# A change to a kernel

A Trainium2 kernel in Tile. Each change is traced through the code before it is run; then its result is given, and at the end why.

## The inputs

From the reference program:

~~~python
D_MODEL = 1024
BATCH = 1
SEQ = 512
DEPTH = 2
N_MIXERS = 2
HEAD_DIM = 64
N_MIX_HEADS = 12
N_MEM_HEADS = 4
MEM_LEN = 256
D_MIX = N_MIX_HEADS * HEAD_DIM
D_MEM = N_MEM_HEADS * HEAD_DIM
D_CAT = D_MIX + D_MEM
D_FF = -(-8 * D_MODEL // (3 * 256)) * 256
N_REL_BUCKETS = 32
REL_MAX_EXACT = 16
REL_MAX_DIST = 2048
Q_BLOCK = 128
NSA_KV_HEADS = 2
NSA_GROUP = N_MIX_HEADS // NSA_KV_HEADS
CMP_LEN = 32
CMP_STRIDE = 16
CMP_HIDDEN = 256
SEL_BLOCK = 64
N_SEL = 16
WINDOW = 512
N_BRANCH = 3
FORCE_BONUS = 1e4
NSA_IN = D_MIX + 6 * NSA_KV_HEADS * HEAD_DIM + N_MIX_HEADS * N_BRANCH + D_MEM
Q_LORA = 256
KV_LORA = 128
IDX_HEADS = 8
IDX_DIM = 64
DSA_TOPK = 256
DSA_IN = Q_LORA + KV_LORA + IDX_DIM + IDX_HEADS + D_MEM
N_NSA_LAYERS = (DEPTH + 1) // 2
N_DSA_LAYERS = DEPTH // 2
NEG = -1e30
EPS = 1e-6
kernel_name = 'hybrid_nsa_dsa_memory_trunk'
~~~

The reference program's inputs, by name, type and shape:

~~~text
x: float32 [1, 512, 1024]
mem: float32 [1, 256, 1024]
rel_bias: float32 [32, 12]
norm_mix: float32 [2, 1024]
norm_ffn: float32 [2, 1024]
norm_mem: float32 [2, 1024]
w_mem_kv: float32 [2, 1024, 512]
w_out: float32 [2, 1024, 1024]
ffn_gate: float32 [2, 1024, 2816]
ffn_up: float32 [2, 1024, 2816]
ffn_down: float32 [2, 2816, 1024]
nsa_w_in: float32 [1, 1024, 1828]
nsa_gate_b: float32 [1, 36]
nsa_cmp_pos_k: float32 [1, 32, 64]
nsa_cmp_pos_v: float32 [1, 32, 64]
nsa_cmp_k_w1: float32 [1, 2048, 256]
nsa_cmp_k_b1: float32 [1, 256]
nsa_cmp_k_w2: float32 [1, 256, 64]
nsa_cmp_k_b2: float32 [1, 64]
nsa_cmp_v_w1: float32 [1, 2048, 256]
nsa_cmp_v_b1: float32 [1, 256]
nsa_cmp_v_w2: float32 [1, 256, 64]
nsa_cmp_v_b2: float32 [1, 64]
dsa_w_in: float32 [1, 1024, 712]
dsa_q_norm: float32 [1, 256]
dsa_kv_norm: float32 [1, 128]
dsa_w_q_up: float32 [1, 256, 768]
dsa_w_uk: float32 [1, 128, 12, 64]
dsa_w_uv: float32 [1, 128, 12, 64]
dsa_w_q_idx: float32 [1, 256, 512]
dsa_kidx_norm: float32 [1, 64]
norm_final: float32 [1024]
~~~

## The kernel

This version passes the check below. Parts that the changes do not touch are left out, as marked.

~~~python
import math
from contextlib import ExitStack
import concourse.bass as bass
import concourse.tile as tile
from concourse import mybir
from concourse._compat import with_exitstack
F32 = mybir.dt.float32
F32R = mybir.dt.float32r
AF = mybir.ActivationFunctionType
OP = mybir.AluOpType
AX = mybir.AxisListType
PSUM = bass.MemoryType.PSUM
T, D, NT, KD = 512, 1024, 4, 8
H, DH, NMEM, MEML = 12, 64, 4, 256
DFF = 2816
NEG = -1e30
EPS = 1e-6
NB, MAXD, EXACT = 32, 2048, 16
RW = 640
SW = 512
CW = 912
NCMP, CL, CS, CHID = 31, 32, 16, 256
# ... lines 23 to 29 stand in the diff
PTM = 100000
SBE = 2
PTE = 2
TKO = (1,2,3)
SB0 = 4
SB1 = 3
PT0 = 3
PT1 = 2
OT = 2
BANKS = dict(s=2, t=3, o=2, f=1)
# ... lines 40 to 43 left out
PP0 = ("s","t","oo","fot","st")
PH0 = ("s","t","o","f","st")
PF = ("sst","","","t","t","o","f")
LAG = 3
# ... lines 48 to 54 left out
PT = ("st","t","","fst","o")
# ... lines 56 to 59 left out
PRE_ = (0,0,0,1)
# ... lines 61 to 84 left out
def _pool(tc, **k):
    return tc.tile_pool(**({} if 'space' in k else dict(reuse_waits='tile')), **k)
@with_exitstack
def tile_trunk(ctx: ExitStack, tc: tile.TileContext, A, out):
    nc = tc.nc
    dve, act, pool, pe, dma = nc.vector, nc.scalar, nc.gpsimd, nc.tensor, nc.sync.dma_start
    const = ctx.enter_context(_pool(tc, name="const", bufs=1))
    big = ctx.enter_context(_pool(tc, name="big", bufs=1))
    dram = ctx.enter_context(_pool(tc, name="dram", bufs=1, space=bass.MemoryType.DRAM))
    uid = [0]
    WP = {}
    def weights(wb, rb=2, over=False):
# ... lines 97 to 102 left out
        WP.update(es=es, w=wb, r=rb, p=es.enter_context(tc.tile_pool(name=nm("wp"), bufs=1, side="right", reuse_waits="tile")))
    HS = {}
    def hslots(fp, order):
        HS.update(fp=fp, order=order, n=0)
    def hslot(dt=F32R):
        tag = HS["order"][HS["n"] % len(HS["order"])]
        HS["n"] += 1
        where = HS["fp"] if tag == "hx" else WP["h"]
        return where.tile([128, 1024], dt, name=nm("hh"), tag=tag, bufs=2)
    class Two:
        def __init__(self, a, b):
            self.t = a, b
        def __getitem__(self, at):
            p, k, n = at
            if isinstance(k, slice):
                return self.t[k.start // 4][p, 0:k.stop - k.start, n]
            return self.t[k // 4][p, k % 4, n]
    class Lent:
        def __init__(self, own, lent):
            self.own, self.lent = own, lent
        def tile(self, shape, dt, name=None, tag=None, bufs=1):
            if tag in self.lent:
                where, tag, bufs = self.lent[tag]
                return where.tile(shape, dt, name=name, tag=tag, bufs=bufs)
            return self.own.tile(shape, dt, name=name, tag=tag, bufs=bufs)
    def nm(s):
        uid[0] += 1
        return f"{s}_{uid[0]}"
    def f(ap):
        return ap.bitcast(F32)
    def small(shape, tag, bufs=4):
        return const.tile(shape, F32, name=nm(tag), tag=tag, bufs=bufs)
    ident = const.tile([128, 128], F32, name="ident")
    pool.iota(ident, pattern=[[1, 128]], base=0, channel_multiplier=-1, allow_small_or_imprecise_dtypes=True)
    dve.tensor_scalar(ident, ident, 0.0, None, op0=OP.is_equal)
# ... lines 138 to 145 left out
    def bank(role):
        tags = PS[role]
        PS[role] = tags[1:] + tags[:1]
        return psum.tile([128, 512], F32, name=nm(role), tag=tags[0], bufs=BANKS[tags[0]])
    def phase(s, t, o, f, x, X="", Z=""):
        PS.update(s=s, t=t, o=o, f=f, x=x, X=X, Z=Z)
    def bcast_rows(src, n, dst):
        dma(dst, bass.AP(tensor=src.tensor, offset=src.offset, ap=[[0, dst.shape[0]], [1, n]]))
    def gain(src, where, bufs=1):
        g = where.tile([128, D], F32, name=nm("g"), tag="g", bufs=bufs)
        bcast_rows(src, D, g)
        return g
    def row_rstd(src, scr):
        ss = small([128, 1], "ss")
        act.activation(scr, src, AF.Square, accum_out=ss)
        r = small([128, 1], "rstd")
        pool.tensor_scalar(r, ss, 1.0 / D, EPS, op0=OP.mult, op1=OP.add)
        pool.tensor_tensor(r, r, mhalf[:, 0:1], op=OP.pow)
        return r
    def norm_steps(g, np_, use, by_pool, use_half=None):
        part = {}
        def pre(t):
            sq = np_.tile([128, 512], F32, name=nm("sq"), tag="sq", bufs=1)
# ... lines 169 to 172 left out
        def after(t):
            xn = np_.tile([128, D], F32, name=nm("xn"), tag="xn", bufs=2)
            s1 = small([128, 1], "ss2")
# ... lines 176 to 193 left out
    def scale_row(src, r, g, dst, by_pool=(0, 0)):
        for j in range(2):
            scale_half(src, r, g, dst, j, by_pool[j])
    def split(src, hi, lo):
        act.copy(hi, src)
        dve.tensor_sub(lo, src, f(hi))
    def to_T(src, hi, lo, t):
        for k0 in (0, 4):
            p = bank("x")
            for k in range(4):
                pe.transpose(p[:, k * 128:(k + 1) * 128], src[:, (k0 + k) * 128:(k0 + k + 1) * 128], ident)
            q = slice(t * 128, (t + 1) * 128)
            split(p.rearrange("p (k q) -> p k q", k=4), hi[:, k0:k0 + 4, q], lo[:, k0:k0 + 4, q])
    def split_pool(src, hi, lo):
        pool.tensor_scalar(hi, src, 1.0, 0.0, op0=OP.mult, op1=OP.add)
        pool.tensor_sub(lo, src, f(hi))
    def split_ap(src, hi, lo):
        act.copy(hi, src)
        pool.tensor_sub(lo, src, f(hi))
    ENG = split, split_ap, split_pool
    def wpieces(rv, by_col, eng=split):
        a, b = rv.shape[1], rv.shape[2]
        out_ = []
        if by_col:
            cuts = [(slice(None), slice(c, min(b, c + 128))) for c in range(0, b, 128)]
        else:
            st = max(1, 1024 // b)
            cuts = [(slice(c, min(a, c + st)), slice(None)) for c in range(0, a, st)]
        for ca, cb in cuts:
            v = rv[:, ca, cb]
            m = v.shape[1] * v.shape[2]
            hi, lo = [WP["p"].tile([128, 1024], F32R, name=nm(x), tag=x, bufs=WP["w"])
                      for x in ("whi", "wlo")]
            h, l = [x[:, :m].rearrange("p (a b) -> p a b", b=v.shape[2]) for x in (hi, lo)]
            eng(v, h, l)
# ... lines 229 to 238 stand in the diff
        dma(rv, src)
        return wpieces(rv, by_col, eng)
    def mm3(o, ah, al, bh, bl, start, stop):
        pe.matmul(o, ah, bh, start=start, stop=False)
        pe.matmul(o, ah, bl, start=False, stop=False)
        pe.matmul(o, al, bh, start=False, stop=stop)
    def proj_T(xh, xl, nk, W, n, evac, N=512, tag="f", eng=split, where=None):
        step = min(512, 1024 // nk // 128 * 128)
        for c0 in range(0, n, step):
            cn = min(step, n - c0)
            ws = wsplit(W[:, c0:c0 + cn].rearrange("(k p) c -> p k c", p=128), True, where, eng=eng)
            for m, (wh, wl) in enumerate(ws):
                o = bank(tag)[:, :N]
                for k in range(nk):
                    mm3(o, wh[:, k], wl[:, k], xh[:, k, :N], xl[:, k, :N], k == 0, k == nk - 1)
                evac(c0 // 128 + m, o)
    def proj_tok(xh, xl, nk, load, n, evac, step, nt=NT, tag="f"):
        ks = []
        for k0 in range(0, nk, step):
            ks += [(wh[:, j, :], wl[:, j, :]) for wh, wl in load(k0, min(step, nk - k0)) for j in range(wh.shape[1])]
        for t in range(nt):
            s = slice(t * 128, (t + 1) * 128)
            o = bank(tag)[:, :n]
            for k, (wh, wl) in enumerate(ks):
                mm3(o, xh[:, k, s], xl[:, k, s], wh, wl, k == 0, k == nk - 1)
            evac(t, o)
    def rows(W, where=None, eng=split):
        return lambda k0, kn: wsplit(W[k0 * 128:(k0 + kn) * 128, :].rearrange("(k p) c -> p k c", p=128), False,
                                     where, eng=eng)
# ... lines 268 to 273 left out
    def dup_hl(p, hi, lo):
        for s in (slice(0, 64), slice(64, 128)):
            act.copy(hi[s], p)
            dve.tensor_sub(lo[s], p, f(hi[s]))
    scrd = dram.tile([H, RW], F32, name="relrow")
    skd = dram.tile([H, 128, SW], F32, name="relskew")
    def build_rows(rp):
        rb = rp.tile([NB, H], F32, name="rb")
        dma(rb, A["rel_bias"])
# ... lines 283 to 294 left out
        pool.iota(pc, pattern=[[0, 1]], base=0, channel_multiplier=1, allow_small_or_imprecise_dtypes=True)
        dve.tensor_scalar(bk, bk, pc, None, op0=OP.is_equal)
        p = bank("o")
        pe.matmul(p[:H], rb, bk, start=True, stop=True)
        row = rp.tile([H, RW], F32, name="row")
        dve.memset(row[:, T:], NEG)
        dve.tensor_copy(row[:, :T], p[:H])
        dma(scrd, row)
    def build_skew():
        a = scrd[:]
# ... lines 305 to 315 stand in the diff
        def ek(m, p):
            for s in range(2):
                dup_hl(p[s * 64:(s + 1) * 64], kmh[:, 2 * m + s, :], kml[:, 2 * m + s, :])
        proj_T(mt[0], mt[1], KD, W[:, 0:256], 256, ek, N=MEML, eng=ENG[MWK[i][0]], where=where)
        def ev(t, p):
            v = p.rearrange("p (h d) -> p h d", h=NMEM)
            if f32:
                act.copy(vm[:, t], v)
                return
            act.copy(vm[t][:, :, 0:64], v)
            dve.tensor_sub(vm[t][:, :, 64:128], v, f(vm[t][:, :, 0:64]))
        proj_tok(mt[0], mt[1], KD, rows(W[:, 256:512], where, ENG[MWK[i][1]]), 256, ev, 4, nt=2)
    def o_evac(o, odd, st, work, dsth, dstl, n, bufs=1):
        s = slice(64, 128) if odd else slice(0, 64)
        if not odd:
            st["tmp"] = work.tile([128, n], F32, name=nm("otmp"), tag="otmp", bufs=bufs)
            st["cf"] = work.tile([128, n], F32, name=nm("ocat"), tag="ocat", bufs=bufs)
        act.copy(st["tmp"][s], o[64:128, :n])
        dve.tensor_add(st["cf"][s], o[0:64, :n], st["tmp"][s])
        if odd:
            split(st["cf"], dsth, dstl)
    def pt_piece(work, blocks, bufs, by_pool=False, wide=4):
        p = bank("t")
        n = len(blocks)
        for j, b in enumerate(blocks):
            pe.transpose(p[:, j * 128:(j + 1) * 128], b, ident)
        w = 128 * (wide or n)
        hi = work.tile([128, w], F32R, name=nm("pth"), tag="pth", bufs=bufs)
        lo = work.tile([128, w], F32R, name=nm("ptl"), tag="ptl", bufs=bufs)
# ... lines 345 to 367 left out
    def mem_attend(qm, kv, work, dst, f32=False):
        kmh, kml, vm = kv
        for pr in range(2):
            for hp in range(2):
# ... lines 372 to 394 left out
                st = {}
# ... lines 396 to 417 left out
    def head_attend(nb, pr, q, kh, kl, v, M, fac, neg, identr, o, started, work, sbb, ptb, wide=4, rows_=None):
# ... lines 419 to 427 left out
        for j in range(2):
# ... lines 429 to 435 left out
            for brs, rh, rl in groups:
                p = bank("s")
                wd = n * len(brs)
                pv = p[:, :wd]
# ... lines 440 to 484 left out
    def out_units(stage, W, cat, mcat, res, eng=split_pool, pre=None, after=None, between=None, catA=None, where=None):
        def load(half):
            ws = []
            for k in stage[::2]:
                src = W[k * 128:(k + 2) * 128, half * 512:(half + 1) * 512]
                ws += wsplit(src.rearrange("(k p) c -> p k c", p=128), False, eng=eng)
            return [(wh[:, j, :], wl[:, j, :]) for wh, wl in ws for j in range(wh.shape[1])]
        def one(half, t, ks):
            s = slice(t * 128, (t + 1) * 128)
            cs = slice(half * 512, (half + 1) * 512)
            o = bank("f")
            for j, k in enumerate(stage):
                xh, xl = [(mcat[x][:, k - 6, s] if mcat and k >= 6 else
                           catA[x][:, k, s] if catA and k < 2 else cat[x][:, k, s]) for x in range(2)]
                mm3(o, xh, xl, ks[j][0], ks[j][1], j == 0, j == len(stage) - 1)
            if where:
                c = where.tile([128, 512], F32, name=nm("rad"), tag="rad", bufs=RAB)
                act.copy(c, o)
                pool.tensor_add(res[t][:, cs], c, res[t][:, cs])
            else:
                dve.tensor_add(res[t][:, cs], o, res[t][:, cs])
        if after is None:
            for half in range(2):
                ks = load(half)
                for t in range(NT):
                    one(half, t, ks)
                    yield
        else:
            both = [load(half) for half in range(2)]
            between()
            for t in range(NT):
                one(0, t, both[0])
                pre(t)
                one(1, t, both[1])
                after(t)
# ... lines 520 to 692 stand in the diff
        for _ in g:
            pass
    rs_slot = big.tile([128, NT, D], F32, name="res", tag="res")
    res = [rs_slot[:, t, :] for t in range(NT)]
    kvd = [dram.tile([128, n], F32, name=f"kv1{j}") for j, n in enumerate((1024, 1024, 512))]
    with ExitStack() as L0:
        weights(WB0)
        phase(*PP0)
        W0 = A["nsa_w_in"][0]
        lp = L0.enter_context(_pool(tc, name="l0", bufs=1))
# ... lines 703 to 707 left out
        gates = lp.tile([128, NT, 36], F32, name="gates")
        C = lp.tile([128, 3, NT, 4, 32], F32, name="C")
        pool.memset(C, NEG)
        xh = big.tile([128, KD, T], F32R, name="xh0", tag="xh")
        xl = big.tile([128, KD, T], F32R, name="xl0", tag="xl")
        def p_q(m):
            proj_T(xh, xl, KD, W0[:, m * 128:(m + 1) * 128], 128,
                   lambda _, p: stack_hl(p, 0.125, [qs[2 * m], qs[2 * m + 1]]), eng=ENG[PQE[m]])
        with ExitStack() as MA:
            mp = MA.enter_context(_pool(tc, name="ma", bufs=1))
            kv0 = [mp.tile([128, NMEM, MEML], F32R, name=n) for n in ("kmh", "kml")]
            kv0.append([mp.tile([128, NMEM, 128], F32R, name=f"vm{t}") for t in range(2)])
            with _pool(tc, name="st", bufs=1) as sp:
                xm, rs = [], []
# ... lines 722 to 726 left out
                    scr = sp.tile([128, D], F32, name=nm("xn"), tag="xn", bufs=2)
# ... lines 728 to 734 left out
                for t in range(NT):
                    xn = sp.tile([128, D], F32, name=nm("xn"), tag="xn", bufs=2)
# ... lines 737 to 753 left out
            def e_raw(m, p):
                for g in range(2):
                    for par in range(2):
                        src = p[g * 64:(g + 1) * 64, :].rearrange("p (u j a) -> p a j u", a=2, j=8)[:, par]
# ... lines 758 to 763 left out
            proj_T(xh, xl, KD, W0[:, 1572:1828], 256, lambda m, p: stack_hl(p, 0.125, qm[2 * m:2 * m + 2]),
                   eng=ENG[PRE_[1]])
# ... lines 766 to 875 left out
            def cbias(c):
                for h in range(4 * c, 4 * c + 4):
# ... lines 878 to 880 left out
                    for x in range(NT):
                        n = (T - 1 - 31 - 128 * x) // 16 + 1
                        src = bass.AP(tensor=a.tensor, offset=a.offset + 31 + 128 * x, ap=[a.ap[0], [16, n]])
# ... lines 884 to 892 left out
            drain(ma)
        lq = L0.enter_context(_pool(tc, name="lq", bufs=1))
        qs.update({h: lq.tile([128, T], F32R, name=f"qs{h}") for h in range(4, H)})
# ... lines 896 to 936 left out
        with _pool(tc, name="work0", bufs=1) as work:
            units = iter(())
            stages = ST0
            st = [{}, {}]
            for h in range(H):
                g = h // 6
                steps1(ORDH[h])
                if h == 4:
                    cat = [big.tile([128, KD, T], F32R, name=f"cat0{x}", tag=n) for x, n in enumerate(("xh", "xl"))]
                if h in stages:
                    drain(units)
                    units = out_units(stages[h], A["w_out"][0], cat, mcat, res, catA=catA)
                M = lp.tile([128, T], F32, name=nm("M"), tag="M", bufs=2)
                skew(M, h, T)
                for pr in range(2):
                    c = slice(pr * 256, (pr + 1) * 256)
                    o = bank("o")[:, :256]
# ... lines 954 to 963 left out
                    o_evac(o, h % 2, st[pr], work, *[(catA if h < 4 else cat)[x][:, h // 2, c] for x in range(2)], 256, OT)
                    next(units, None)
            drain(units)
    W1_ = A["dsa_w_in"][0]
    keep = ctx.enter_context(_pool(tc, name="keep", bufs=1))
    wi = keep.tile([128, NT, 8], F32, name="wi")
    sco = {1: keep.tile([128, 256], F32, name="sco1")}
    with ExitStack() as F:
        ng = F.enter_context(_pool(tc, name="npf0", bufs=1))
# ... lines 973 to 979 stand in the diff
            gu0.append(gu_load(0, fp, 0))
        X, to_X = x_halves(fp)
        phase(*PL0)
        drain(out_units(STL0, A["w_out"][0], cat, None, res, split,
                        *norm_steps(gain(A["norm_ffn"][0], np_), np_, to_X, NSP), before_ffn))
        phase(*PF)
# ... lines 986 to 992 stand in the diff
            b = big.tile([128, 4096], F32R, name="s1fl", tag="fl")
            cqh, cql = [b[:, j * 1024:(j + 1) * 1024].rearrange("p (a q) -> p a q", a=2) for j in range(2)]
            ckh, ckl, kih, kil = [b[:, 2048 + j * T:2048 + (j + 1) * T] for j in range(4)]
            LA["lat"] = cqh, cql, ckh, ckl, kih, kil
            cn2, gq, rl2 = [ip.tile([128, n], F32, name=f"in1{x}", tag=x) for n, x in ((1024, "a"), (1024, "b"), (512, "c"))]
            scr = gq[:, 512:768]
            bcast_rows(A["dsa_q_norm"][0], 256, gq[:, 0:256])
            bcast_rows(A["dsa_kv_norm"][0], 128, gq[:, 256:384])
            bcast_rows(A["dsa_kidx_norm"][0], 64, gq[:, 384:448])
            secs = [(0, 256), (256, 128), (384, 64)]
            def e_in(t, p):
                ss = small([128, 3], "ss3")
                for j, (a, n) in enumerate(secs):
                    act.activation(scr[:, :n], p[:, a:a + n], AF.Square, scale=float(n) ** -0.5, accum_out=ss[:, j:j + 1])
                r = small([128, 3], "rstd3")
                pool.tensor_scalar(r, ss, 1.0, EPS, op0=OP.mult, op1=OP.add)
                pool.tensor_tensor(r, r, mhalf[:, 0:3], op=OP.pow)
                cn = cn2[:, t % 2 * 512:(t % 2 + 1) * 512]
                for j, (a, n) in enumerate(secs):
                    k = 2 if j == 2 else 1
                    dve.scalar_tensor_tensor(cn[:, a:a + k * n].rearrange("p (k n) -> p k n", k=k),
                                             p[:, None, a:a + n].to_broadcast([128, k, n]), r[:, j:j + 1],
                                             gq[:, None, a:a + n].to_broadcast([128, k, n]), op0=OP.mult, op1=OP.mult)
                dve.tensor_scalar(wi[:, t, :], p[:, 448:456], 8.0 ** -0.5 * 64.0 ** -0.5, None, op0=OP.mult)
                p2 = bank("t")
                for j in (3, 0, 1, 2):
                    pe.transpose(p2[:, j * 128:(j + 1) * 128], cn[:, j * 128:(j + 1) * 128], ident)
                q = slice(t * 128, (t + 1) * 128)
                split(p2[:, 384:512], kih[:, q], kil[:, q])
                split(p2[:, 0:256].rearrange("p (a q) -> p a q", a=2), cqh[:, :, q], cql[:, :, q])
                split(p2[:, 256:384], ckh[:, q], ckl[:, q])
            hl_ = big.tile([128, 8, T], F32R, name="qi", tag="fh")
            qi = [hl_[:, h, :] for h in range(8)]
            LA["qi"] = qi
            def scores(i, by_pool, where=None):
                n = (i + 1) * 128
                for h in range(8):
                    o = bank("s")[:, :n]
# ... lines 1031 to 1033 left out
                    if where is None:
                        rl = rl2[:, h % 2 * 256:(h % 2 + 1) * 256]
                    else:
                        rl = where.tile([128, T], F32, name=nm("rl"), tag="rl", bufs=RL)
                    act.activation(rl[:, :n], o, AF.Relu)
                    w = wi[:, i, h:h + 1]
                    if by_pool:
                        d = sco[i] if h == 0 else rl[:, :n]
                        pool.tensor_scalar(d, rl[:, :n], w, 0.0, op0=OP.mult, op1=OP.add)
                        if h:
                            pool.tensor_add(sco[i], sco[i], rl[:, :n])
                    elif h == 0:
                        dve.tensor_scalar(sco[i], rl[:, :n], w, None, op0=OP.mult)
                    else:
                        dve.scalar_tensor_tensor(sco[i], rl[:, :n], w, sco[i], op0=OP.mult, op1=OP.add)
# ... lines 1049 to 1068 stand in the diff
                o = bank("f")[:, :456]
                for k, (wh, wl) in enumerate(ks):
                    mm3(o, xh[:, k, s], xl[:, k, s], wh, wl, k == 0, k == KD - 1)
                e_in(t, o)
                if t % 2:
                    q_half(t // 2)
                if t == 1:
                    scores(1, SP1)
            return each
# ... lines 1078 to 1091 stand in the diff
        phase(*PP1)
        lp = L1.enter_context(_pool(tc, name="l1", bufs=1))
        cqh, cql, ckh, ckl, kih, kil = LA["lat"]
        xh, xl = LA["x"]
        identr = lp.tile([128, 128], F32R, name="identr")
        dve.tensor_copy(identr, ident)
        neg = [None] + [lp.tile([128, (i + 1) * 128], F32R, name=f"neg{i}") for i in range(1, NT)]
        with ExitStack() as EARLY:
            ep = EARLY.enter_context(tc.tile_pool(name="early1", bufs=1, side="right", reuse_waits="tile"))
            qm = [ep.tile([128, T], F32R, name=f"qm1{h}") for h in range(NMEM)]
            sco.update({i: ep.tile([128, (i + 1) * 128], F32, name=f"sco{i}") for i in (2, 3)})
            IDX = ExitStack()
            ep = IDX.enter_context(tc.tile_pool(name="idx", bufs=1, side="right", reuse_waits="tile"))
            def topk(i):
                for r in range(TOPK // 8):
# ... lines 1107 to 1109 left out
                    if r % 4 == 3:
                        yield
                dve.tensor_scalar(neg[i], sco[i], -2e38, NEG, op0=OP.is_gt, op1=OP.mult)
            def values():
                wv = A["dsa_w_uv"][0].rearrange("r h d -> r (h d)")
                ws = wsplit(wv.rearrange("r (a c) -> r a c", a=2), False)
                vhl = [(h_[:, j, :], l_[:, j, :]) for h_, l_ in ws for j in range(h_.shape[1])]
                for t in range(NT):
                    q = slice(t * 128, (t + 1) * 128)
                    for a in range(2):
                        p = bank("f")[:, :384]
                        mm3(p, ckh[:, q], ckl[:, q], vhl[a][0], vhl[a][1], True, True)
                        pv = p.rearrange("p (h d) -> p h d", d=64)
# ... lines 1123 to 1142 left out
            cat = [big.tile([128, KD, T], F32R, name=f"cat1{x}", tag=n) for x, n in enumerate(("xh", "xl"))]
# ... lines 1144 to 1149 left out
            work = EARLY.enter_context(tc.tile_pool(name="mwork1", bufs=1, side="right", reuse_waits="tile"))
            heads = {}
            def prep(m):
# ... lines 1153 to 1166 left out
                raw = wraw(128)[:, :128]
                dma(raw, A["dsa_w_uk"][0].rearrange("r h d -> r (h d)")[:, m * 128:(m + 1) * 128])
                wd = raw.rearrange("p (s d) -> p s d", s=2)[:, :, None, :].to_broadcast([128, 2, 2, 64])
                wh = w.tile([128, 2, 2, 64], F32R, name=nm("ukh"), tag="ukh", bufs=1)
                wl = w.tile([128, 2, 2, 64], F32R, name=nm("ukl"), tag="ukl", bufs=1)
                split_pool(wd, wh, wl)
                for s in range(2):
# ... lines 1174 to 1176 left out
                    pv = p.rearrange("p (k b n) -> p k b n", b=1, n=128)
# ... lines 1178 to 1189 left out
            st = [None, None]
# ... lines 1191 to 1210 left out
            def early():
                for m in range(EH // 2):
                    prep(m)
                    yield
                    for h in (2 * m, 2 * m + 1):
                        part(h, 0, WE_, SBE, PTE, 1, 3)
                        yield
            def select():
                for i in TKO:
                    yield from topk(i)
            todo = dict(t=select(), v=values(), m=mem_attend(qm, kv1, work, [x[:, 6:8, :] for x in cat], True), h=early())
            if UNITS:
                todo["u"] = out_units((6, 7), A["w_out"][1], cat, None, res, where=work if RAB else None)
            for step in ORDL:
                next(todo[step], None)
            for step in "vmhtu":
                drain(todo.get(step, ()))
        phase(*PH1)
        units = iter(())
        stages = ST1
        with _pool(tc, name="work1", bufs=1) as work:
            for h in range(H):
                s = h % 2
                if s == 0 and max(h + 2, EH) < H and h + 2 >= EH:
                    prep(h // 2 + 1)
                if h in stages:
                    drain(units)
                    units = out_units(stages[h], A["w_out"][1], cat, None, res)
                for pr in range(1 if h < EH else 0, 2):
                    part(h, pr, work, SB1, PT1, OT)
                    next(units, None)
            drain(units)
        del WE_
    with ExitStack() as F:
# ... lines 1245 to 1251 stand in the diff
            gu0.append(gu_load(1, fp, 0))
        X, to_X = x_halves(fp)
        phase(*PL1)
        drain(out_units(STL1, A["w_out"][1], cat, None, res, split,
                        *norm_steps(gain(A["norm_ffn"][1], np_), np_, to_X, NSP), before_ffn))
        phase(*PF)
        gfin = gain(A["norm_final"], np_)
        def out_half(t, xn, j):
            c = slice(j * 512, (j + 1) * 512)
            dma(out[0, t * 128:(t + 1) * 128, c], xn[:, c])
        ffn(1, fp, gu0, X, res,
            lambda: norm_steps(gfin, np_, None, (0, 0), out_half))
    WP["es"].close()
_INS = ['x', 'mem', 'rel_bias', 'norm_mix', 'norm_ffn', 'norm_mem', 'w_mem_kv', 'w_out', 'ffn_gate', 'ffn_up',
        'ffn_down', 'nsa_w_in', 'nsa_gate_b', 'nsa_cmp_pos_k', 'nsa_cmp_pos_v', 'nsa_cmp_k_w1', 'nsa_cmp_k_b1',
# ... lines 1267 to 1286 left out
~~~

## The check

Each version is built for the chip and then run in the instruction-level simulator with its race detector on. The run must end, and the outputs must be finite and agree with the reference within bounds. A version can fail by a data race, a semaphore race, a deadlock, NaN or inf, wrong values, a read of memory that it has not written, or a refusal by the build. The simulator fills memory that was never written with NaN and refuses most reads of bytes that still belong to an earlier tile. Tile gives a tile its slot at its first write; tiles of one tag take their slots in the order in which the code first writes them, while other ready work may be reordered; a deadlock over slots is found when the kernel is built.

## Change 1, to the kernel above

~~~diff
--- before.py
+++ after.py
@@ -23,7 +23,9 @@
 TOPK = 128
 WB0 = 3
 WBH0 = 2
-WBF = 4
+WBF = 3
+CHUNK = (2, 5, 3, 4)
+RQ = 6
 WB1 = 2
 EH = 6
 WE = 6
@@ -229,10 +231,12 @@
             out_.append((h, l))
         return out_
     def wraw(n, where=None):
+        assert n <= 1024
         if where is not None:
-            return where.tile([128, 2048], F32, name=nm("rawb"), tag="rawb", bufs=2)
-        assert n <= 1024
+            return rq(where)
         return WP["p"].tile([128, 1024], F32, name=nm("raw"), tag="raw", bufs=WP["r"])
+    def rq(fp, dt=F32):
+        return fp.tile([128, 1024], dt, name=nm("rq"), tag="rq", bufs=RQ)
     def wsplit(src, by_col, where=None, eng=split):
         a, b = src.shape[1], src.shape[2]
         rv = wraw(a * b, where)[:, :a * b].rearrange("p (a b) -> p a b", b=b)
@@ -305,11 +309,11 @@
         dma(skd, bass.AP(tensor=a.tensor, offset=a.offset + 127, ap=[[RW, H], [-1, 128], [1, SW]]))
     def skew(dst, h, n, a=0):
         dma(dst, skd[h, :, a:a + n])
-    def mem_kv(i, xm, rs, wk, kv, mt, f32=False, where=None):
+    def mem_kv(i, xm, rs, wk, kv, mt, f32=False, where=None, inplace=False):
         kmh, kml, vm = kv
         g = gain(A["norm_mem"][i], wk)
         for t in range(2):
-            xn = wk.tile([128, D], F32, name=nm("xn"), tag="xn", bufs=2)
+            xn = xm[t] if inplace else wk.tile([128, D], F32, name=nm("xn"), tag="xn", bufs=2)
             scale_row(xm[t], rs[t], g, xn, MSP[i])
             to_T(xn, mt[0], mt[1], t)
         W = A["w_mem_kv"][i]
@@ -520,173 +524,180 @@
                 yield
     def ctile(fp, tag):
         return fp.tile([128, 512], F32, name=nm(tag), tag=tag, bufs=1)
+    def dtile(fp, tag, dt=F32):
+        return fp.tile([128, 2048], dt, name=nm(tag), tag=tag, bufs=1)
     def x_halves(fp):
-        fh, fl, th, tl = [big.tile([128, 2 if n == "fl" else 4, 4, 256], F32R, name=nm("X" + n), tag=n)
-                          for n in ("fh", "fl", "xh", "xl")]
-        X = dict(B11=fh[:, 0:2], B21=fh[:, 2:4], B22=fl[:, 0:2], T1=th[:, 0:2], T3=th[:, 2:4], T2=tl[:, 0:2],
-                 T4=tl[:, 2:4])
-        own = []
+        fh, fl, th, tl = [big.tile([128, 4, 4, 256], F32R, name=nm("X" + n), tag=n) for n in ("fh", "fl", "xh", "xl")]
+        X = dict(B11=fh[:, 0:2], B21=fh[:, 2:4], B22=fl[:, 0:2], B12=fl[:, 2:4], T1=th[:, 0:2], T3=th[:, 2:4],
+                 T2=tl[:, 0:2], T4=tl[:, 2:4])
+        X["dhi"] = fl[:, 2:4].rearrange("p a k q -> p (a k q)")
+        F_ = {}
         def use(t, xn):
-            if not own:
-                own.extend(WP["p"].tile([128, 4, 256], F32, name=nm("xf"), tag=x, bufs=WP["w"]) for x in ("whi", "wlo"))
-            f11, f21 = own
+            if not F_:
+                for tag, names in (("dlo", ("B11", "B21")), ("draw", ("B12", "B22"))):
+                    d = dtile(fp, tag).rearrange("p (a k q) -> p a k q", a=2, k=4)
+                    F_.update({n: d[:, j] for j, n in enumerate(names)})
             q = slice(t % 2 * 128, (t % 2 + 1) * 128)
-            for k0 in (0, 4):
+            for j in range(2):
                 p = bank("x")
                 for k in range(4):
-                    pe.transpose(p[:, k * 128:(k + 1) * 128], xn[:, (k0 + k) * 128:(k0 + k + 1) * 128], ident)
+                    pe.transpose(p[:, k * 128:(k + 1) * 128], xn[:, (4 * j + k) * 128:(4 * j + k + 1) * 128], ident)
                 pv = p.rearrange("p (k q) -> p k q", k=4)
-                if t < 2:
-                    d = X["B21" if k0 else "B11"]
-                    split(pv, d[:, 0, :, q], d[:, 1, :, q])
-                    act.copy((f21 if k0 else f11)[:, :, q], pv)
-                elif k0 == 0:
-                    f12, t1, t3, t2, t4 = [ctile(fp, n).rearrange("p (k q) -> p k q", k=4)
-                                           for n in ("e", "c11", "c12", "c22", "c21")]
-                    dve.tensor_sub(t1, f11[:, :, q], pv)
-                    act.copy(f12, pv)
-                else:
-                    dve.scalar_tensor_tensor(t2, t1, -1.0, pv, op0=OP.mult, op1=OP.subtract)
-                    dve.tensor_sub(t3, pv, f12)
-                    d = X["B22"]
-                    split(pv, d[:, 0, :, q], d[:, 1, :, q])
-                    dve.scalar_tensor_tensor(t4, t2, -1.0, f21[:, :, q], op0=OP.mult, op1=OP.subtract)
-                    for n, x, eng in (("T2", t2, split), ("T1", t1, split_ap), ("T3", t3, split), ("T4", t4, split_ap)):
-                        eng(x, X[n][:, 0, :, q], X[n][:, 1, :, q])
+                n = f"B{j + 1}{t // 2 + 1}"
+                split(pv, X[n][:, 0, :, q], X[n][:, 1, :, q])
+                act.copy(F_[n][:, :, q], pv)
+        def sums():
+            f11, f12, f21, f22 = [F_[n] for n in ("B11", "B12", "B21", "B22")]
+            dve.tensor_sub(f11, f11, f12)
+            dve.tensor_sub(f12, f22, f12)
+            dve.scalar_tensor_tensor(f22, f11, -1.0, f22, op0=OP.mult, op1=OP.subtract)
+            split(f22, X["T2"][:, 0], X["T2"][:, 1])
+            split(f11, X["T1"][:, 0], X["T1"][:, 1])
+            dve.scalar_tensor_tensor(f21, f22, -1.0, f21, op0=OP.mult, op1=OP.subtract)
+            split(f12, X["T3"][:, 0], X["T3"][:, 1])
+            split(f21, X["T4"][:, 0], X["T4"][:, 1])
+        X["sums"] = sums
         return X, use
     def gu_load(i, fp, c):
-        cs = slice(c * 256, (c + 1) * 256)
-        R = fp.tile([128, 2, 8, 2, 128], F32, name=nm("rawb"), tag="rawb", bufs=2)
-        for m, n in enumerate(("ffn_gate", "ffn_up")):
-            dma(R[:, m].rearrange("p k i c -> p k (i c)"), A[n][i][:, cs].rearrange("(k p) c -> p k c", p=128))
+        R = []
+        for m in range(2):
+            for j in range(2):
+                r = rq(fp).rearrange("p (m k c) -> p m k c", m=2, k=4)
+                for g, n in enumerate(("ffn_gate", "ffn_up")):
+                    dma(r[:, g], A[n][i][j * 512:(j + 1) * 512, c * 256 + m * 128:c * 256 + m * 128 + 128]
+                        .rearrange("(k p) c -> p k c", p=128))
+                R.append(r)
         return R
-    def gu_unit(i, fp, c, R, X, hh, hl):
-        A11, A12, A21, A22 = R[:, :, 0:4, 0, :], R[:, :, 4:8, 0, :], R[:, :, 0:4, 1, :], R[:, :, 4:8, 1, :]
+    def piece(src, pair=None):
+        hi, lo = pair or [WP["p"].tile([128, 1024], F32R, name=nm(x), tag=x, bufs=WP["w"]) for x in ("whi", "wlo")]
+        hi, lo = [x.rearrange("p (m k c) -> p m k c", m=2, k=4) for x in (hi, lo)]
+        split(src, hi, lo)
+        return hi, lo
+    def prod(o, w, x, first):
+        xh, xl = x[:, 0], x[:, 1]
+        for m in range(2):
+            oc = o[:, m * 256:(m + 1) * 256]
+            for k in range(4):
+                a, b = w[0][:, m, k], w[1][:, m, k]
+                pe.matmul(oc, a, xh[:, k], start=first and m == 0 and k == 0, stop=False, skip_group_check=True)
+                pe.matmul(oc, a, xl[:, k], start=False, stop=False, skip_group_check=True)
+                pe.matmul(oc, b, xh[:, k], start=False, stop=m == 1 and k == 3, skip_group_check=True)
+    G, U = slice(0, 256), slice(256, 512)
+    def hid(m, half, o, d, sign, hh, hl):
+        act.activation(d[:, G], o[:, G], AF.Silu, scale=sign)
+        if sign > 0:
+            dve.tensor_mul(d[:, U], o[:, U], d[:, G])
+        else:
+            dve.scalar_tensor_tensor(d[:, U], o[:, U], -1.0, d[:, G], op0=OP.mult, op1=OP.mult)
+        q = slice(m * 512 + half * 256, m * 512 + half * 256 + 256)
+        split(d[:, U], hh[:, q], hl[:, q])
+    def gu_plain(fp, R, X, hh, hl):
+        w = [piece(r) for r in R[:3]]
+        w.append(piece(R[3], [rq(fp, F32R) for _ in range(2)]))
+        for half in range(2):
+            for m in range(2):
+                o = bank("X")
+                for j in range(2):
+                    prod(o, w[2 * m + j], X[f"B{j + 1}{half + 1}"], j == 0)
+                hid(m, half, o, ctile(fp, ("c11", "c21")[m]), 1.0, hh, hl)
+                yield
+    def gu_unit(fp, R, X, hh, hl):
+        A11, A12, A21, A22 = R
         xb = bank("X")
-        st = {}
-        def piece(src):
-            hi, lo = [WP["p"].tile([128, 2, 4, 128], F32R, name=nm(x), tag=x, bufs=WP["w"]) for x in ("whi", "wlo")]
-            split(src, hi, lo)
-            return hi, lo
-        def prod(o, w, x, first):
-            xh, xl = X[x][:, 0], X[x][:, 1]
-            for m in range(2):
-                oc = o[:, m * 256:(m + 1) * 256]
-                for k in range(4):
-                    a, b = w[0][:, m, k], w[1][:, m, k]
-                    pe.matmul(oc, a, xh[:, k], start=first and m == 0 and k == 0, stop=False,
-                              skip_group_check=True)
-                    pe.matmul(oc, a, xl[:, k], start=False, stop=False, skip_group_check=True)
-                    pe.matmul(oc, b, xh[:, k], start=False, stop=m == 1 and k == 3, skip_group_check=True)
-        def hid(m, half, g, u, sign):
-            d = ctile(fp, "c21") if m == 1 and half == 0 else None
-            sg, h = (d[:, 0:256], d[:, 256:512]) if d is not None else (g, u)
-            act.activation(sg, g, AF.Silu, scale=sign)
-            if sign > 0:
-                dve.tensor_mul(h, u, sg)
-            else:
-                dve.scalar_tensor_tensor(h, u, -1.0, sg, op0=OP.mult, op1=OP.mult)
-            q = slice(m * 512 + half * 256, m * 512 + half * 256 + 256)
-            split(h, hh[:, q], hl[:, q])
-        G, U = slice(0, 256), slice(256, 512)
-        prod(xb, piece(A11), "B11", True)
+        prod(xb, piece(A11), X["B11"], True)
         c11 = ctile(fp, "c11")
         act.copy(c11, xb)
-        yield
+        yield 1
         z = bank("Z")
-        prod(z, piece(A12), "B21", True)
+        prod(z, piece(A12), X["B21"], True)
         dve.tensor_add(c11, z, c11)
-        hid(0, 0, c11[:, G], c11[:, U], 1.0)
-        yield
+        hid(0, 0, c11, c11, 1.0, hh, hl)
+        yield 2
         s1 = fp.tile([128, 2, 4, 128], F32, name=nm("S"), tag="S", bufs=1)
-        pool.tensor_add(s1, A21, A22)
-        pool.tensor_add(A21, A11, A21)
-        pool.tensor_add(A11, s1, A11)
-        pool.tensor_add(A12, A11, A12)
-        prod(xb, piece(A11), "T2", False)
+        dve.tensor_add(s1, A21, A22)
+        dve.tensor_add(A21, A11, A21)
+        dve.tensor_add(A11, s1, A11)
+        prod(xb, piece(A11), X["T2"], False)
         c12 = ctile(fp, "c12")
         act.copy(c12, xb)
-        yield
+        yield 6
         z = bank("Z")
-        prod(z, piece(s1), "T1", True)
+        prod(z, piece(s1), X["T1"], True)
         c22 = ctile(fp, "c22")
         act.copy(c22, z)
+        dve.tensor_add(A12, A11, A12)
+        yield 5
+        prod(xb, piece(A21), X["T3"], False)
+        dve.tensor_add(c22, xb, c22)
+        hid(1, 1, c22, c22, -1.0, hh, hl)
+        yield 7
+        prod(z, piece(A12), X["B22"], False)
+        dve.tensor_add(c12, z, c12)
+        hid(0, 1, c12, c12, 1.0, hh, hl)
+        yield 3
+        prod(xb, piece(A22), X["T4"], False)
+        hid(1, 0, xb, ctile(fp, "c21"), -1.0, hh, hl)
+        yield 4
+    def tiles_of(hs):
+        return [[x[j][:, m * 512:(m + 1) * 512] for x in hs for m in range(2)] for j in range(2)]
+    def down_w(i, fp, a, b, half, his, los):
+        src = A["ffn_down"][i][a * 256:b * 256, half * 512:(half + 1) * 512]
+        raw = dtile(fp, "draw")
+        dma(raw[:, :(b - a) * 1024].rearrange("p (k c) -> p k c", c=512), src.rearrange("(k p) c -> p k c", p=128))
+        for j in range(b - a):
+            split(raw[:, j * 1024:(j + 1) * 1024], his[j], los[j])
+        return [(his[k // 2][:, k % 2 * 512:(k % 2 + 1) * 512], los[k // 2][:, k % 2 * 512:(k % 2 + 1) * 512])
+                for k in range(2 * (b - a))]
+    def down_mm(t, half, ks, hh, hl, res):
+        s, cs = slice(t * 128, (t + 1) * 128), slice(half * 512, (half + 1) * 512)
+        p = bank("s")
+        for k, (wh, wl) in enumerate(ks):
+            mm3(p, hh[k][:, s], hl[k][:, s], wh, wl, k == 0, k == len(ks) - 1)
+        dve.tensor_add(res[t][:, cs], p, res[t][:, cs])
+    def halves_of(x):
+        return [x[:, j * 1024:(j + 1) * 1024] for j in range(2)]
+    def down_chunks(i, fp, a, b, half, hs, X, res):
+        ks = down_w(i, fp, a, b, half, halves_of(X["dhi"]), halves_of(dtile(fp, "dlo", F32R)))
         yield
-        prod(xb, piece(A21), "T3", False)
-        dve.tensor_add(c22, xb, c22)
-        hid(1, 1, c22[:, G], c22[:, U], -1.0)
-        yield
-        prod(z, piece(A12), "B22", False)
-        dve.tensor_add(c12, z, c12)
-        hid(0, 1, c12[:, G], c12[:, U], 1.0)
-        yield
-        prod(xb, piece(A22), "T4", False)
-        hid(1, 0, xb[:, G], xb[:, U], -1.0)
-        yield
-    def ffn(i, fp, gu0, X, res, fin, early=None, other=None):
-        Wd = A["ffn_down"][i]
-        parts = [(0, 3), (3, 6), (6, 9), (9, 11)]
-        for pi, (a, b) in enumerate(parts):
-            hs = []
-            units = []
-            if other and pi == 1:
+        hh, hl = tiles_of(hs)
+        for t in (2, 3, 0, 1):
+            down_mm(t, half, ks, hh, hl, res)
+            yield
+    def ffn(i, fp, gu0, X, res, fin, early=None, other=None, mt=None):
+        parts = [(0, 1), (1, 3), (3, 5), (5, 7), (7, 9), (9, 11)]
+        part_of = {c: pi for pi, (a, b) in enumerate(parts) for c in range(a, b)}
+        hs = {}
+        for c in range(parts[-1][1]):
+            hs[c] = hslot(), hslot()
+            R = gu_load(i, fp, c) if c else gu0[0]
+            if c == 0:
+                drain(gu_plain(fp, R, X, *hs[c]))
+                X["sums"]()
+                continue
+            if c == 2 and other:
                 other()
-            for c in range(a, b):
-                hs.append((hslot(), hslot()))
-                R = gu_load(i, fp, c) if c else gu0[0]
-                u = gu_unit(i, fp, c, R, X, *hs[-1])
-                if c == 0:
-                    next(u)
-                    next(u)
-                    units.append(u)
-                    continue
-                if c == 1:
-                    next(u)
-                    next(u)
-                    drain(units.pop())
-                drain(u)
-            hh, hl = [[x[j][:, m * 512:(m + 1) * 512] for x in hs for m in range(2)] for j in range(2)]
-            last = pi == len(parts) - 1
-            nk = 2 * (b - a)
-            if last:
-                assert nk <= 4
-                both = []
-                for half in range(2):
-                    src = Wd[a * 256:b * 256, half * 512:(half + 1) * 512]
-                    both.append([(wh[:, j, :], wl[:, j, :])
-                                 for wh, wl in wsplit(src.rearrange("(k p) c -> p k c", p=128), False, fp)
-                                 for j in range(wh.shape[1])])
-                pre, after = fin()
-                each = early(fp) if early else lambda t: None
-                for t in range(NT):
-                    s = slice(t * 128, (t + 1) * 128)
-                    for half in range(2):
-                        cs = slice(half * 512, (half + 1) * 512)
-                        p = bank("s")
-                        for k, (wh, wl) in enumerate(both[half]):
-                            mm3(p, hh[k][:, s], hl[k][:, s], wh, wl, k == 0, k == nk - 1)
-                        dve.tensor_add(res[t][:, cs], p, res[t][:, cs])
-                        (after if half else pre)(t)
-                    if t >= LAG:
-                        each(t - LAG)
-                for t in range(NT - LAG, NT):
-                    each(t)
-                return
+            pi = part_of[c]
+            a, b = parts[pi - 1] if pi > 1 else parts[0]
+            half = c - parts[pi][0]
+            chunks = down_chunks(i, fp, a, b, half, [hs[k] for k in range(a, b)], X, res)
+            for step in gu_unit(fp, R, X, *hs[c]):
+                if step == 1 or step in CHUNK:
+                    next(chunks)
+            drain(chunks)
+        a, b = parts[-1]
+        both = [down_w(i, fp, a, b, 0, *[[rq(fp, F32R) for _ in range(2)] for _ in range(2)]),
+                down_w(i, fp, a, b, 1, halves_of(X["dhi"]), halves_of(dtile(fp, "dlo", F32R)))]
+        hh, hl = tiles_of([hs[c] for c in range(a, b)])
+        pre, after = fin()
+        each = early(fp) if early else lambda t: None
+        for t in range(NT):
             for half in range(2):
-                cs = slice(half * 512, (half + 1) * 512)
-                acc = [bank("s") for t in range(NT)]
-                for k0 in range(0, nk, 4):
-                    kn = min(4, nk - k0)
-                    src = Wd[a * 256 + k0 * 128:a * 256 + (k0 + kn) * 128, cs]
-                    ws = wsplit(src.rearrange("(k p) c -> p k c", p=128), False, fp)
-                    ks = [(wh[:, j, :], wl[:, j, :]) for wh, wl in ws for j in range(wh.shape[1])]
-                    for t in range(NT):
-                        s = slice(t * 128, (t + 1) * 128)
-                        for j, (wh, wl) in enumerate(ks):
-                            k = k0 + j
-                            mm3(acc[t], hh[k][:, s], hl[k][:, s], wh, wl, k == 0, k == nk - 1)
-                        if k0 + kn == nk:
-                            dve.tensor_add(res[t][:, cs], acc[t], res[t][:, cs])
+                down_mm(t, half, both[half], hh, hl, res)
+                (after if half else pre)(t)
+            if t >= LAG:
+                each(t - LAG)
+        for t in range(NT - LAG, NT):
+            each(t)
     def norm_to(g, hi, lo, np_):
         return norm_steps(g, np_, lambda t, xn: to_T(xn, hi, lo, t), NSP)
     def drain(g):
@@ -973,7 +984,7 @@
         ip = F.enter_context(_pool(tc, name="inp", bufs=1))
         fp = F.enter_context(_pool(tc, name="ffn0", bufs=1))
         np_ = Lent(ng, dict(xn=(fp, "hx", 2), sq=(fp, "S", 1)))
-        hslots(fp, ("raw", "whi", "hx", "hx", "wlo", "raw", "whi", "wlo"))
+        hslots(fp, ("raw", "raw", "whi", "whi", "wlo", "wlo", "hx", "hx"))
         gu0 = []
         def before_ffn():
             weights(WBF, over=True)
@@ -986,7 +997,8 @@
         LA = {}
         def fin():
             LA["x"] = [big.tile([128, KD, T], F32R, name=f"x1{n}", tag=n) for n in ("xh", "xl")]
-            return norm_to(gain(A["norm_mix"][1], np_), *LA["x"], np_)
+            nl = Lent(ng, dict(xn=(WP["h"], "wlo", 2), sq=(fp, "S", 1)))
+            return norm_to(gain(A["norm_mix"][1], ng), *LA["x"], nl)
         def in_proj(fp):
             phase(*PT)
             xh, xl = LA["x"]
@@ -1049,20 +1061,30 @@
                 pool.affine_select(out=sco[i][:, i * 128:n], in_=sco[i][:, i * 128:n], pattern=[[-1, 128]],
                                    compare_op=OP.is_ge, fill=NEG, base=0, channel_multiplier=1)
             LA["scores"] = scores
-            ws = [w for k0 in (0, 4)
-                  for w in wsplit(W1_[k0 * 128:(k0 + 4) * 128, 0:456].rearrange("(k p) c -> p k c", p=128), False, fp)]
-            ks = [(wh[:, j, :], wl[:, j, :]) for wh, wl in ws for j in range(wh.shape[1])]
-            raw = fp.tile([128, 2048], F32, name=nm("rawb"), tag="rawb", bufs=2)[:, :1024]
+            ks = []
+            for k0 in (0, 4):
+                raw = dtile(fp, "draw")[:, :1824].rearrange("p (k c) -> p k c", c=456)
+                dma(raw, W1_[k0 * 128:(k0 + 4) * 128, 0:456].rearrange("(k p) c -> p k c", p=128))
+                for k in (0, 2):
+                    if k0 + k < 6:
+                        pair = [WP["p"].tile([128, 1024], F32R, name=nm(x), tag=x, bufs=WP["w"]) for x in ("whi", "wlo")]
+                    else:
+                        pair = [WP["h"].tile([128, 1024], F32R, name=nm("w3"), tag="whi", bufs=2) for _ in range(2)]
+                    pair = [x[:, :912].rearrange("p (k c) -> p k c", c=456) for x in pair]
+                    split(raw[:, k:k + 2, :], *pair)
+                    ks += [(pair[0][:, j, :], pair[1][:, j, :]) for j in range(2)]
+            raw = rq(fp)
             dma(raw.rearrange("p (a c) -> p a c", a=2), A["dsa_w_q_idx"][0].rearrange("(a p) c -> p a c", p=128))
-            wq = fp.tile([128, 2, 2, 512], F32R, name=nm("rawb"), tag="rawb", bufs=2)
-            split(raw.rearrange("p (a c) -> p a c", a=2), wq[:, 0], wq[:, 1])
+            wq = [x.rearrange("p (a c) -> p a c", a=2)
+                  for x in (rq(fp, F32R), fp.tile([128, 1024], F32R, name=nm("S"), tag="S", bufs=1))]
+            split(raw.rearrange("p (a c) -> p a c", a=2), *wq)
             def q_half(u):
                 s = slice(u * 256, (u + 1) * 256)
                 for m in range(4):
                     o = bank("f")[:, :256]
                     c = slice(m * 128, (m + 1) * 128)
                     for k in range(2):
-                        mm3(o, wq[:, 0, k, c], wq[:, 1, k, c], cqh[:, k, s], cql[:, k, s], k == 0, k == 1)
+                        mm3(o, wq[0][:, k, c], wq[1][:, k, c], cqh[:, k, s], cql[:, k, s], k == 0, k == 1)
                     stack_hl(o, 1.0, [q[:, s] for q in qi[2 * m:2 * m + 2]])
             def each(t):
                 s = slice(t * 128, (t + 1) * 128)
@@ -1078,14 +1100,15 @@
         def mem_kv1():
             kp = [ip.tile([128, NMEM, MEML], F32R, name=f"km1{n}", tag=n) for n in "ab"]
             kp.append(ip.tile([128, 2, NMEM, 64], F32, name="vm1", tag="c"))
-            xm = fp.tile([128, 4, D], F32, name="memx1", tag="rawb", bufs=2)
-            mt = [Two(*[hslot().rearrange("p (k q) -> p k q", k=4) for _ in range(2)]) for _ in range(2)]
-            dma(xm[:, 0:2], A["mem"][0].rearrange("(t p) d -> p t d", p=128))
-            rs = [row_rstd(xm[:, t], xm[:, 2 + t]) for t in range(2)]
-            mem_kv(1, [xm[:, t] for t in range(2)], rs, np_, kp, mt, True, fp)
+            xm = [rq(fp) for _ in range(2)]
+            for t in range(2):
+                dma(xm[t], A["mem"][0, t * 128:(t + 1) * 128])
+            rs = [row_rstd(xm[t], fp.tile([128, 1024], F32, name=nm("S"), tag="S", bufs=1)) for t in range(2)]
+            mem_kv(1, xm, rs, ng, kp, mt, True, fp, True)
             for d, x in zip(kvd[:2], kp):
                 dma(d, f(x.rearrange("p a b -> p (a b)")))
             dma(kvd[2], kp[2].rearrange("p t h d -> p (t h d)"))
+        mt = [Two(*[hslot().rearrange("p (k q) -> p k q", k=4) for _ in range(2)]) for _ in range(2)]
         ffn(0, fp, gu0, X, res, fin, in_proj, mem_kv1)
     with ExitStack() as L1:
         weights(WB1)
@@ -1245,7 +1268,7 @@
         ng = F.enter_context(_pool(tc, name="npf1", bufs=1))
         fp = F.enter_context(_pool(tc, name="ffn1", bufs=1))
         np_ = Lent(ng, dict(xn=(fp, "hx", 2), sq=(fp, "S", 1)))
-        hslots(fp, ("hx", "hx", "raw", "whi", "wlo", "raw", "whi", "wlo"))
+        hslots(fp, ("raw", "raw", "whi", "whi", "wlo", "wlo", "hx", "hx"))
         gu0 = []
         def before_ffn():
             weights(WBF, over=True)
~~~

### Trace

1. The hunks, in order.
 - Constants: WBF 4 to 3; new CHUNK = (2, 5, 3, 4) and RQ = 6.
 - `wraw`: with `where` it returns a [128,1024] F32 tile, tag "rq", six slots of 4 KiB. It replaces "rawb", two slots of 16 KiB.
 - `mem_kv`: `inplace` makes xn equal xm[t].
 - `x_halves`, `gu_load`, `gu_unit`, `ffn`: rewritten with B12, `dtile` tags "dlo" and "draw" (8 KiB each), `gu_plain` for chunk 0, `sums`, and down projections interleaved as generators.
 - Layer 0: the hslots order becomes raw,raw,whi,whi,wlo,wlo,hx,hx. `fin` lends xn to WP["h"] tag "wlo". `in_proj` and `mem_kv1` use the new buffers. `mt` is allocated before `ffn`. Layer 1 gets the same slot order.

2. Slot rotation of hh. Each tag in WP["h"] has 2 slots, and "hx" has 2 in fp. Layer 0 calls `hslot` four times for mt before `ffn`: raw,raw,whi,whi. Then hs[0]=(wlo,wlo), hs[1]=(hx,hx), hs[2]=(raw,raw), hs[3]=(whi,whi), hs[4]=(wlo,wlo), hs[5]=(hx,hx), hs[6]=raw, hs[7]=whi, hs[8]=wlo, hs[9]=hx, hs[10]=raw. Layer 1 has hs[0]=raw through hs[3]=hx, ending with hs[10]=wlo.

3. Does hs[2] take the raw slots while mt needs them? At c == 2 `other()` runs before the chunk's `gu_unit` instructions. However, `hs[c] = hslot(), hslot()` comes before it, and mt's `tile()` calls come earlier still. Slots go by first write: mt is first written in `mem_kv` inside `other()`, and hs[2] in `hid` of c=2, after it. mt's whi pair is released before hs[3]. Closed by `if c == 2 and other:` standing ahead of `for step in gu_unit`.

4. Liveness of hs[k] against the chunks. With parts (0,1),(1,3),(3,5)…:
 - c=1: pi=1, so a,b=parts[0]=(0,1), half=0.
 - c=2: half=1 of (0,1).
 - c=3, pi=2: parts[1]=(1,3), half 0. c=4: half 1.
 - c=5,6: (3,5). c=7,8: (5,7). c=9,10: (7,9).
 - The final code does (9,11).
 Every chunk is done once per half.
 Reuse in layer 0: hs[4] takes the wlo of hs[0], finished at c=2. hs[5] takes the hx of hs[1], whose last reads are in c=4's chunks and are drained. hs[6] takes the raw of hs[2], done at c=4. hs[7] takes the whi of hs[3], done at c=6. hs[8] takes hs[4]'s, done at c=6. hs[9] takes hs[5]'s, done at c=8, and hs[10] takes hs[6]'s, done at c=8. The distance of four closes it.

5. Count of `next(chunks)`. `down_chunks` yields 1+4 = 5 times. The steps in order are 1,2,6,5,7,3,4; those hit are 1, 2, 5, 3, 4, which is five. So no StopIteration is raised, and `drain` ends it.

6. PSUM in `gu_unit`. xb accumulates A11·B11 with start, then T2 with first=False, then T3, T4. `stop` on m==1,k==3 is no barrier to later adding. Within `prod`, start comes only at m=0,k=0, clearing the bank's bits; the second half's columns then find clear bits and overwrite. z: the first z=bank("Z") takes A12·B21. The second z takes s1·T1, then B22 is added. Between these `down_mm` uses bank("s") and `gu_plain` uses "X". The PF phase is ("sst","","","t","t","o","f"): s="sst", x="t", X="o", Z="f". s rotates over s,s,t; Z is the single bank f. Banks total 2+3+2+1 = 8. The second Z first write waits for the `dve.tensor_add(c11, z, c11)` read, already traced. Fine.

7. Algebra. The inputs are blocks with B11, B12 (k half 1, tokens half 1, 2), B21, B22. F_ names: `n = f"B{j + 1}{t // 2 + 1}"` gives j=1 as k half 2. In sums: f11 := B11−B12. f12 := B22−B12 =: T3. f22 := −f11−B22 = B12−B11−B22, which is −(B22−B12+B11), as in the old `t2 = -t1 - pv`. f21 := −f22−B21, as in the old t4 = −t2−f21. T1=B11−B12 matches.
 Is scalar_tensor_tensor with out equal to in1 safe? It is elementwise at the same addresses, and it has two tensor inputs, so no 2-port mode. Fine.
 Weights: R order is m outer, j inner: R[0]=(m0,j0), R[1]=(m0,j1), R[2]=(m1,j0), R[3]=(m1,j1). A11 was k 0:4, column group 0; A12 was k 4:8, group 0; A21 was k 0:4, group 1. These agree. s1=A21+A22; A21:=A11+A21; the old A11:=s1+A11; A12:=A11+A12. The new code moves the last after A11's piece, with A11 unmodified. `prod(A21,T3)`, A22·T4 remain.
 Combination: c12 copies xb after T2. c22 = z after T1 = c12 part; here the old hunk's c22 copy and `dve.tensor_add(c22, xb, c22)` stay. c12 = z+c12 with z=T1+B22. Same order as before.

8. `hid` in the new form: d=c11 with o=c11: Silu in place over G, then mul U by G into U. For m=1,half=0: o=xb, d=c21; one PSUM input each. Same as the old sg,h=d case.

9. `gu_plain`: pieces w[0..2] come from WP tags whi/wlo with WBF=3 slots, w[3] from two rq tiles. The rq count: R has four live plus two equals six = RQ. All four w live until the generator ends. Afterwards c=1's four rq loads rotate: they take slots as R's are freed by the splits. w[3]'s pair sits in slots 5 and 6; no cyclic wait. The prefetch of `gu0` is in `before_ffn`, ahead of everything. For c=1 `piece(A11)` needs whi slot 1, released when w[0]'s last reads (half 1, m 0) finish. Fine.

10. F_ tiles "dlo" and "draw" are F32, last read in `sums`. `down_w` at c=1 then takes "draw" and "dlo". X["dhi"] is fl[:, 2:4], the same storage as B12, whose matmul reads are in `gu_plain` only. The write of `his` follows those reads and the tile tracking orders them. Does any `gu_unit` read B12? Its names are B11, B21, T2, T1, T3, B22, T4: no. In `dhi`, [2,4,256] flattened is 2048 columns, matching `halves_of`.
 big tag "fl" previously had shape [128,2,4,256] here; now 4. `b = big.tile([128, 4096]…tag="fl")` already sizes the slot to 16 KiB, so no growth.

11. The slots of "fl" in `in_proj`. `b = big.tile(... tag="fl")` is s1fl, first written in `e_in`, whose first call is each(0) at t=3 (LAG=3). X's fl tile must be released first. But `both` holds `halves_of(X["dhi"])`, read by `down_mm(t, 1, both[1])` for t = 0..3. In the loop, t=3 runs both `down_mm` calls and then `each(0)`. So dhi's last read precedes b's first write. Closed by `if t >= LAG:` standing after the half loop.
 x1 hi/lo take tags xh/xl: their first write is in after(0), while T1..T4 were last read at c=10. Fine. qi on "fh": B11/B21 done.

12. `in_proj` buffers. `early(fp)` runs before the t loop. "draw" is taken twice; down_w's raws were split already. First k0=0: pairs whi/wlo of WP["p"] for 0,2, then k0=4: k=0 gives a third pair; k=2 gives WP["h"] tag "whi", two. WP["p"] had three slots each, free after chunk 10. WP["h"] "whi" was last hs[7], read in c=9,10's chunks. Free. `nl` lends xn to WP["h"] "wlo": last hs[8], read by part (7,9) at c=9,10. Free. hs[9]=hx, hs[10]=raw stay for the final part. Closed.
 rq: the final `both[0]` holds four rq tiles; `raw = rq(fp)` and `wq[0]` are two more: six. "S" serves wq[1] for good, but `nl` also lends sq to (fp,"S",1), and `norm_steps.pre` writes sq for each t. wq[1] is first written in `early(fp)`, before pre(0) is traced.

13. Is that a deadlock? The order of first writes of tag "S" (bufs=1): s1 of c=10, then wq[1] by `split(raw…, *wq)` in `early`, then sq for t=0. The sq of t=0 must wait for wq[1]'s release, whose last read is in q_half(1), inside each(3), which needs x1 of token tile 3, whose norm needs sq for t=3, queued behind sq for t=0. That is a cycle, provided `pre` allocates from np_ tag "sq". The printed line: `sq = np_.tile([128, 512], F32, name=nm("sq"), tag="sq", bufs=1)`, with np_ = nl passed by `norm_to(..., nl)`. `Lent.tile` sends tag "sq" to (fp, "S", 1). fp is ffn0 in both, and `each = early(fp)` passes the same fp. The pool sizes the tag to 4 KiB, one slot.

14. Can a line break the cycle? Is `sq` perhaps allocated in `fin()` before? No, it stands inside `def pre(t)`, called in the loop after `each = early(fp)`. Does wq[1] get read late? `mm3(o, wq[0][:, k, c], wq[1][:, k, c], …)` in `q_half`, reached by `if t % 2: q_half(t // 2)` at each(1) and each(3), traced at and after the loop. LAG=3 puts each(0) after t=3's norm, so sq(0..3) are all traced before q_half(0). `pre`'s allocation is unconditional in the printed line. The old code kept wq in "rawb", apart from "S". No release closes this.

15. Other risk places, briefly. `mem_kv1` uses "S" as scratch at c=2, released at once. `gain` from ng tag "g" has bufs 1, as before. Space: rawb 32 KiB gives way to rq 24 plus dlo/draw 16 and WBF saves 8; the full total is hidden.

16. Weighing. The arithmetic, slot rotation and PSUM use all hold. The single slot of tag "S" is claimed by wq[1] before the four squares of the norm from `fin`, and its readers depend on those squares. This is certain on every schedule, because the first writes of one tag follow code order. The forecast is that the build finds a deadlock over slots.

Verdict before the run: it deadlocks (chance of passing: 7 in 100).

### Result

The version deadlocked.

~~~text
DeadlockException: Deadlock detected!
Tile sq_1227_7553 (needed by I-7555, InstActivation from kernel.py::172) is waiting for a slot of tag 'S' of pool 'ffn0' (bufs=1); all of that tag's slots are held by S_1225_7536.
Tile xn_1251_7684 (needed by I-7686, InstActivation from kernel.py::178) is waiting for a slot of tag 'wlo' of pool 'wp_238' (bufs=2); all of that tag's slots are held by xn_1231_7572, xn_1241_7628.
If the tiles on a line above must be live at the same time, raise bufs= for their tag or give some of them another tag.
  line 1306, in kernel: with _tile.TileContext(nc, schedule_with_timeline_sim=True) as tc:
~~~

## Trying a fix

Steps 13 and 14 found this fault: S_1225_7536 is `wq[1]`, and sq_1227_7553 is the first norm square. The xn_1251_7684 line is likely a consequence, the earlier xn tiles waiting on that norm. The squares need another tag; `c11` has their size and is free after the last `gu_unit`.

~~~diff
--- before.py
+++ after.py
@@ -998,5 +998,5 @@
         def fin():
             LA["x"] = [big.tile([128, KD, T], F32R, name=f"x1{n}", tag=n) for n in ("xh", "xl")]
-            nl = Lent(ng, dict(xn=(WP["h"], "wlo", 2), sq=(fp, "S", 1)))
+            nl = Lent(ng, dict(xn=(WP["h"], "wlo", 2), sq=(fp, "c11", 1)))
             return norm_to(gain(A["norm_mix"][1], ng), *LA["x"], nl)
         def in_proj(fp):
~~~

`ctile` already gives `c11` the shape [128, 512] in F32, exactly the square's, so no space is added. Its last reader belongs to chunk 10, and `in_proj` takes no `c11` on the printed lines. The squares then follow one another, while `wq[1]` keeps "S". The "rq" tag still needs six slots. The risk is a second fault hidden so far, in values, space or left-out lines; the printed lifetimes make passing likely. Chance of passing: 82 in 100.

The patched version passed the check.

The run confirms the cause and that `c11` serves. The tag "wlo" kept its two slots and the build still went through, so the run also bears out the second line as a consequence of the first. It was no chip run. The patch cures the fault: the squares leave "S", and the printed lines show no overlap or part of the change given up. That `in_proj` takes no `c11` was checked on printed lines only.

## Why change 1 failed

The deciding rule comes from the stated rules of the check: a tile takes its slot at its first write, and one tag's first writes keep code order. Before the change, `wq` was one tile of tag "rawb", which had two slots. No long-lived operand sat in "S", so the squares lent to that tag could not wait on a reader that needed them.

On a chip. The build stops while the instructions are being ordered, so no program exists and nothing reaches a chip.

The trace in hindsight. The forecast was right, and for the real cause. Step 13 decided it, and step 14 closed the ways out.

Step 9 says that all four `w` live until the generator ends. In `gu_plain` the last reads of `w[0]` and `w[1]` are at half 1, m 0, one step before the end, as that step's own remark on `piece(A11)` assumes. Nothing else in the step turns on this.

One slip stands in step 14: `q_half` is reached at each(1) and each(3), "traced at and after the loop". With LAG = 3 only `each(0)` is traced inside the loop, at t = 3. Both `each(1)` and `each(3)` come after it, which does not alter the cycle.

Step 12 called "wlo" free. The message agrees that hs[8] had left, since two `xn` tiles hold the slots, but the trace did not foresee the third `xn` waiting there. The patched version settles the open space total of step 15, since it builds with the same tags and sizes.

To carry over. When a change parks a long-lived operand in a one-slot tag, list every later borrower of that tag, including those reached through a lending table such as `Lent`. Check whether the operand's last read depends on one of them.
